# A change to a kernel

A Trainium2 kernel in Tile for eight cores. Each change is traced through the code before it is run; then its result is given, and at the end why.

## The inputs

From the reference program:

~~~python
D_MODEL = 1024
BATCH = 1
SEQ = 2048
DEPTH = 2
N_MIXERS = 2
N_GLA = (DEPTH + 1) // 2
N_POOL = DEPTH // 2
GLA_HEADS = 4
GLA_KD = D_MODEL // 2
GLA_VD = D_MODEL
GLA_DK = GLA_KD // GLA_HEADS
GLA_DV = GLA_VD // GLA_HEADS
GLA_GATE_RANK = 16
GLA_GATE_NORMALIZER = 16.0
GLA_CHUNK = 64
GLA_IN = 2 * GLA_KD + 2 * GLA_VD + GLA_GATE_RANK
POOL_EXPAND = 2
POOL_WIDTH = POOL_EXPAND * D_MODEL
POOL_WINDOWS = (2, 4, 8, 16)
POOL_GROUPS = len(POOL_WINDOWS)
POOL_GW = POOL_WIDTH // POOL_GROUPS
DEEPNORM_ALPHA = (2.0 * DEPTH) ** 0.25
DEEPNORM_BETA = (8.0 * DEPTH) ** -0.25
LN_EPS = 1e-5
RMS_EPS = 1e-6
kernel_name = "gla_pool_interleaved_deepnorm"
_drawn_inputs = setup_float32
def setup_float32(seed: int = 0) -> dict:
    key = jax.random.key(0)
    ks = jax.random.split(key, 16)
    f32 = jnp.float32
    nrm = lambda k, s, sc: (jax.random.normal(k, s, f32) * sc)
    return {
        "x": jax.random.normal(ks[0], (BATCH, SEQ, D_MODEL), f32),
        "gla_w_in": nrm(ks[1], (N_GLA, D_MODEL, GLA_IN), D_MODEL ** -0.5),
        "gla_w_gk": nrm(ks[2], (N_GLA, GLA_GATE_RANK, GLA_KD), GLA_GATE_RANK ** -0.5),
        "gla_b_gk": nrm(ks[3], (N_GLA, GLA_KD), 0.02),
        "gla_norm_w": 1.0 + nrm(ks[4], (N_GLA, GLA_DV), 0.02),
        "gla_w_out": nrm(ks[5], (N_GLA, GLA_VD, D_MODEL), GLA_VD ** -0.5 * DEEPNORM_BETA),
        "pool_w_in": nrm(ks[6], (N_POOL, D_MODEL, 2 * POOL_WIDTH), D_MODEL ** -0.5),
        "pool_w_grp": nrm(ks[7], (N_POOL, POOL_GROUPS, POOL_GW, POOL_GW), POOL_GW ** -0.5),
        "pool_b_grp": nrm(ks[8], (N_POOL, POOL_GROUPS, POOL_GW), 0.02),
        "pool_scale": 1.0 + nrm(ks[9], (N_POOL, POOL_WIDTH), 0.02),
        "pool_w_out": nrm(ks[10], (N_POOL, POOL_WIDTH, D_MODEL), POOL_WIDTH ** -0.5 * DEEPNORM_BETA),
        "ln_g": 1.0 + nrm(ks[11], (DEPTH, D_MODEL), 0.02),
        "ln_b": nrm(ks[12], (DEPTH, D_MODEL), 0.02),
    }
def setup_float32(seed=0):
    import zlib
    import numpy as np
    out = dict(_drawn_inputs(seed))
    spreads = {}
    factors = {'gla_b_gk': 8.0, 'gla_norm_w': 8.0, 'pool_b_grp': 8.0, 'pool_scale': 8.0}
    for name, (base, spread) in spreads.items():
        noise = np.random.default_rng([zlib.crc32(name.encode()), seed]).standard_normal(out[name].shape)
        drawn = base * np.exp(spread * noise) if base else spread * noise
        out[name] = __import__('jax').numpy.asarray(drawn.astype(out[name].dtype))
    for name, factor in factors.items():
        out[name] = (out[name] * factor).astype(out[name].dtype)
    return out
def setup_inputs():
    return {k: jnp.asarray(v).astype(jnp.bfloat16) for k, v in setup_float32(0).items()}
~~~

## The kernel

This version passes the check below.

~~~python
import ml_dtypes
import numpy as np
import concourse.bass as bass
import concourse.tile as tile
from concourse import mybir
from concourse.libnrt import (
    TRN2_NUM_CORES_PER_NODE,
    PhysicalAddress,
    get_dma_mask_from_physical,
    logical_to_physical_core_id,
)
BF = mybir.dt.bfloat16
F32 = mybir.dt.float32
ACT = mybir.ActivationFunctionType
ALU = mybir.AluOpType
T = 256
ALPHA = 4.0 ** 0.25
WINS = (2, 4, 8, 16)
GROUPS = [list(range(8))]
NODE = TRN2_NUM_CORES_PER_NODE
SYNC_DEP = mybir.DependencyInfo(mybir.DependencyClass.Sync, mybir.DependencyReason.DATA)
def input_shard_spec():
    return {"x": (None, ("core_a", "core_b", "hbm"), None)}
def _same_numbering():
    a = [logical_to_physical_core_id(i, 0, trn_type="TRN2") for i in range(NODE)]
    b = [logical_to_physical_core_id(i, 1, trn_type="TRN2") for i in range(NODE)]
    return a == b
def _target(arm, rank, n_engines, first=0):
    lg = arm.logical - arm.logical % 8 + rank
    phys = logical_to_physical_core_id(lg, arm.node_id_4, trn_type="TRN2")
    pa = PhysicalAddress.from_phys(phys)
    mask = get_dma_mask_from_physical(arm.pa.phys, phys)
    eng = [e for e in range(16) if mask >> e & 1][first:first + n_engines]
    assert len(eng) == n_engines, (hex(mask), n_engines)
    return dict(pid=pa.pnc, routing_id=pa.rid, dma_engine_mask=sum(1 << e for e in eng))
def _tables():
    band = np.zeros((8, 128, 4, 160), np.float32)
    band1 = np.zeros((128, 4, 128), np.float32)
    for r in range(8):
        for g, w in enumerate(WINS):
            for t in range(144):
                cnt = min(r * T + t + 1, w)
                for s in range(max(0, t - w + 1), min(t, 127) + 1):
                    band[r, s, g, t] += 1.0 / cnt
                if t < 128:
                    band[r, t, g, t] -= 1.0
            if r > 0:
                for t in range(16):
                    for s in range(t - w + 1, 0):
                        band[r, 16 + s, g, 144 + t] += 1.0 / w
    for g, w in enumerate(WINS):
        for t in range(128):
            for s in range(max(0, t - w + 1), t + 1):
                band1[s, g, t] += 1.0 / w
            band1[t, g, t] -= 1.0
    ident = np.eye(128, dtype=np.float32)
    caus = (np.arange(128)[:, None] <= np.arange(128)[None, :]).astype(np.float32)
    bf = ml_dtypes.bfloat16
    blob = np.concatenate([caus, band1.reshape(128, 512)], axis=1)
    p = np.arange(128)
    fold = [(p[:, None] % n == p[None, :] % n) for n in (64, 32)]
    fold += [(p[:, None] // n == np.arange(128 // n)[None, :]).repeat(6 * n // 32, axis=1) for n in (64, 32)]
    return np.concatenate(fold, axis=1).astype(np.float32), band.reshape(8, 128, 640).astype(bf), blob.astype(bf), ident.astype(bf)
def kernel(tc, ins, outs):
    nc = tc.nc
    out = outs[0]
    fold_np, band_np, blob_np, id_np = _tables()
    fold_d = nc.inline_tensor(fold_np, name="fold_c")
    band_d = nc.inline_tensor(band_np, name="band_c")
    blob_d = nc.inline_tensor(blob_np, name="blob_c")
    id_d = nc.inline_tensor(id_np, name="id_c")
    ARMS = NODE if _same_numbering() else 4 * NODE
    from contextlib import ExitStack
    with ExitStack() as st:
        sb = st.enter_context(tc.sbuf_pool(name="sb", bufs=1))
        wp = st.enter_context(tc.sbuf_pool(name="wp", bufs=2))
        wr = st.enter_context(tc.sbuf_pool(name="wr", bufs=6))
        ps = st.enter_context(tc.psum_pool(name="ps", bufs=8))
        pa_cm = tc.sbuf_pool(name="pa", bufs=1)
        pa = pa_cm.__enter__()
        def P(shape, dt=F32, name="ps"):
            return ps.tile(shape, dt, name=name, tag="ps")
        def ring(shape, name):
            return wr.tile(shape, BF, name=name, tag="ring")
        big = []
        def load(out_ap, in_ap, depth=3, after=()):
            d = nc.sync.dma_start(out=out_ap, in_=in_ap)
            if len(big) >= depth:
                tc.add_manual_dep(d.ins, big[-depth].ins.name, SYNC_DEP, reason="pace the weight loads")
            for i in after:
                tc.add_manual_dep(d.ins, i.name, SYNC_DEP, reason="an exchange goes first")
            big.append(d)
            return d
        def last_broadcast():
            return [i for i in nc.cur_bb.bb.instructions if "RemoteDMABroadcast" in type(i).__name__][-1]
        win = ins["gla_w_in"][0]
        x_in = ins["x"][0]
        pin = ins["pool_w_in"][0]
        LNEXP = "natural_log_exp_and_others"
        x_sb = sb.tile([128, 2, 1024], BF, name="x_sb")
        for t in range(2):
            nc.sync.dma_start(out=x_sb[:, t, :], in_=x_in[t * 128:(t + 1) * 128, :])
        ident = sb.tile([128, 128], BF, name="ident")
        nc.scalar.dma_start(out=ident[:], in_=id_d[:, :])
        wlr = sb.tile([128, 8, 16], BF, name="wlr")
        nc.scalar.dma_start(out=wlr[:], in_=win[:, 3072:3088].rearrange("(k p) n -> p k n", p=128))
        wgk = sb.tile([17, 512], BF, name="wgk")
        nc.scalar.dma_start(out=wgk[0:16, :], in_=ins["gla_w_gk"][0])
        nc.gpsimd.dma_start(out=wgk[16:17, :], in_=ins["gla_b_gk"][0:1, :])
        wv = ring([128, 8, 1024], "wv")
        vw = [slice(0, 256), slice(256, 512), slice(512, 1024)]
        for i, c in enumerate(vw):
            load(wv[:, :, c], win[:, 1024 + c.start:1024 + c.stop].rearrange("(k p) n -> p k n", p=128), depth=8)
        lrT = sb.tile([17, T], BF, name="lrT")
        nc.gpsimd.memset(lrT[:], 1.0)
        wqk = ring([128, 8, 1024], "wqk")
        wq = wqk[:, :, 0:512]
        wk = wqk[:, :, 512:1024]
        load(wk, win[:, 512:1024].rearrange("(k p) n -> p k n", p=128))
        wg = ring([128, 8, 1024], "wg")
        for h in range(2):
            load(wg[:, :, h * 512:(h + 1) * 512],
                 win[:, 2048 + h * 512:2560 + h * 512].rearrange("(k p) n -> p k n", p=128))
        load(wq, win[:, 0:512].rearrange("(k p) n -> p k n", p=128))
        pid = nc.sync.partition_id()
        grp = pid // 2
        half = pid % 2
        wfx = ring([128, 4, 4, 512], "wfx")
        wus, wgs, wuT, wfm = (wfx[:, i] for i in range(4))
        psb = sb.tile([128, 512], BF, name="psb")
        nc.sync.dma_start(out=psb[:], in_=ins["pool_scale"][0:1, bass.ds(grp * 512, 512)].broadcast_to([128, 512]))
        blob = sb.tile([128, 640], BF, name="blob")
        nc.sync.dma_start(out=blob[:], in_=blob_d[:, :])
        caus = blob[:, 0:128].bitcast(mybir.dt.uint16)
        band1 = blob[:, 128:640].rearrange("p (g c) -> p g c", g=4)
        bandt = sb.tile([128, 640], BF, name="bandt")
        nc.sync.dma_start(out=bandt[:], in_=band_d[bass.ds(pid, 1), :, :].rearrange("o p c -> p (o c)"))
        band = bandt[:].rearrange("p (g c) -> p g c", g=4)
        small = sb.tile([128, 128], BF, name="small")
        nc.gpsimd.memset(small[:], 0.0)
        vecs = [("gla_norm_w", ins["gla_norm_w"][0], 2),
                ("ln_g0", ins["ln_g"][0], 8), ("ln_b0", ins["ln_b"][0], 8),
                ("bgrp", ins["pool_b_grp"][0].rearrange("g w -> (g w)"), 16),
                ("pscale", ins["pool_scale"][0], 16)]
        off = {}
        o = 0
        for nme, ap, n in vecs:
            off[nme] = o
            nc.gpsimd.dma_start(out=small[o:o + n, :], in_=ap.rearrange("(a b) -> a b", b=128))
            o += n
        nsm = o
        cols = sb.tile([128, 64], F32, name="cols")
        def col(nme, i):
            return cols[:, off[nme] + i:off[nme] + i + 1]
        ones = sb.tile([128, 128], BF, name="ones")
        nc.gpsimd.memset(ones[:], 1.0 / 256.0)
        eps6 = sb.tile([128, 4], F32, name="eps6")
        nc.gpsimd.memset(eps6[:, 0:1], 1e-6)
        nc.gpsimd.memset(eps6[:, 1:2], 1e-5)
        g1a = wp.tile([128, 1024], BF, name="g1a", tag="gb")
        b1a = wp.tile([128, 1024], BF, name="b1a", tag="gb")
        mine = pa.tile([128, 8, 132], BF, name="mine")
        nc.gpsimd.memset(mine[:, :, 130:132], 0.0)
        pre = pa.tile([128, 8, 128], BF, name="pre")
        nc.gpsimd.memset(pre[:, 0, :], 0.0)
        sT = pa.tile([128, 4, 3, 128], BF, name="sT")
        nc.gpsimd.memset(sT[:], 0.0)
        ms = tc.manual_schedule(engines={mybir.EngineType.PE, mybir.EngineType.DVE, mybir.EngineType.Activation})
        ms.__enter__()
        nc.scalar.preload_act_table_set(LNEXP)
        xT = sb.tile([128, 8, T], BF, name="xT", tag="xT")
        for t in range(2):
            ts = slice(t * 128, (t + 1) * 128)
            for kh in range(2):
                pt = P([128, 4, 128], BF)
                for k in range(4):
                    nc.tensor.transpose(pt[:, k, :], x_sb[:, t, (kh * 4 + k) * 128:(kh * 4 + k + 1) * 128], ident[:])
                if kh:
                    nc.scalar.activation(xT[:, 4:8, ts], pt[:], ACT.Copy)
                else:
                    nc.vector.tensor_copy(xT[:, 0:4, ts], pt[:])
        v = pa.tile([128, 2, 1024], BF, name="v")
        def vstage(pieces, t):
            c0 = pieces[0].start
            pv = P([128, 512])
            for c in pieces:
                for k in range(8):
                    nc.tensor.matmul(pv[:, c.start - c0:c.stop - c0], lhsT=xT[:, k, t * 128:(t + 1) * 128], rhs=wv[:, k, c],
                                     start=(k == 0), stop=(k == 7))
            nc.scalar.activation(v[:, t, c0:c0 + 512], pv[:], ACT.Copy)
        plr = P([16, T])
        for k in range(8):
            nc.tensor.matmul(plr[:], lhsT=wlr[:, k, :], rhs=xT[:, k, :], start=(k == 0), stop=(k == 7))
        nc.vector.tensor_copy(lrT[0:16, :], plr[:])
        vstage(vw[0:2], 0)
        gx = pa.tile([128, 4, T], F32, name="gx", tag="e4", bufs=3)
        ga = pa.tile([128, 4, T], F32, name="ga", tag="e4", bufs=3)
        bc = pa.tile([128, 4, T], F32, name="bc", tag="e4", bufs=3)
        pgs = []
        for hp in range(2):
            pg = P([128, 2, T])
            pgs.append(pg)
            for j in range(2):
                h = hp * 2 + j
                nc.tensor.matmul(pg[:, j, :], lhsT=wgk[:, h * 128:(h + 1) * 128], rhs=lrT[:], start=True, stop=True)
        for hp in range(2):
            pg = pgs[hp]
            hs = slice(hp * 2, hp * 2 + 2)
            nc.scalar.activation(ga[:, hs], pg[:], ACT.Abs)
            nc.vector.tensor_scalar(gx[:, hs], pg[:], 0.0, None, op0=ALU.min)
        for hp in range(2):
            hs = slice(hp * 2, hp * 2 + 2)
            nc.scalar.activation(ga[:, hs], ga[:, hs], ACT.Exp, scale=-1.0)
            nc.scalar.activation(ga[:, hs], ga[:, hs], ACT.Ln, bias=1.0)
            for j in range(2):
                h = hp * 2 + j
                nc.vector.tensor_tensor_scan(bc[:, h, :], gx[:, h, :], ga[:, h, :], 0.0, op0=ALU.add, op1=ALU.subtract)
        bc4 = bc[:].rearrange("p h (c s) -> p h c s", c=2)
        sc = sb.tile([128, 6, 4], F32, name="sc")
        cen = bc4[:, :, :, 63]
        last = bc[:, :, T - 1]
        cenb = sb.tile([128, 4, 2], F32, name="cenb")
        nc.vector.tensor_copy(cenb[:], cen)
        nc.vector.tensor_copy(sc[:, 5, :], last)
        nc.vector.tensor_tensor(bc4, bc4, cenb[:].unsqueeze(3).broadcast_to([128, 4, 2, 128]), op=ALU.subtract)
        nc.vector.tensor_copy(sc[:, 0:2, :].rearrange("p a h -> p h a"), cenb[:])
        nc.vector.tensor_tensor(sc[:, 2, :], sc[:, 5, :], sc[:, 0, :], op=ALU.subtract)
        nc.vector.tensor_tensor(sc[:, 3, :], sc[:, 5, :], sc[:, 1, :], op=ALU.subtract)
        nc.vector.tensor_tensor(sc[:, 4, :], sc[:, 1, :], sc[:, 0, :], op=ALU.subtract)
        EA = pa.tile([128, 4, 2, 128], F32, name="EA", tag="e4", bufs=3)
        EI = pa.tile([128, 4, 2, 128], F32, name="EI", tag="e4", bufs=3)
        for hs in (slice(0, 2), slice(2, 4)):
            nc.scalar.activation(EI[:, hs], bc4[:, hs], ACT.Exp, scale=-1.0 / 16.0)
        nc.scalar.activation(sc[:], sc[:], ACT.Exp, scale=1.0 / 16.0)
        nc.scalar.activation(EA[:], bc4, ACT.Exp, scale=1.0 / 16.0)
        vstage(vw[0:2], 1)
        vstage(vw[2:3], 0)
        vstage(vw[2:3], 1)
        kA = pa.tile([128, 4, T], BF, name="kA")
        kC = pa.tile([128, 4, T], BF, name="kC", tag="c2", bufs=2)
        def kstage(hp):
            pk = P([128, 2, T])
            for j in range(2):
                h = hp * 2 + j
                for k in range(8):
                    nc.tensor.matmul(pk[:, j, :], lhsT=wk[:, k, h * 128:(h + 1) * 128], rhs=xT[:, k, :],
                                     start=(k == 0), stop=(k == 7))
            nc.vector.tensor_tensor(kA[:, hp * 2:hp * 2 + 2, :], pk[:],
                                    EI[:, hp * 2:hp * 2 + 2].rearrange("p h c s -> p h (c s)"), op=ALU.mult)
            for j in range(2):
                h = hp * 2 + j
                for c in range(2):
                    nc.vector.tensor_scalar(kC[:, h, c * 128:(c + 1) * 128], kA[:, h, c * 128:(c + 1) * 128],
                                            sc[:, 2 + c, h:h + 1], None, op0=ALU.mult)
        qA = pa.tile([128, 4, 2, 128], BF, name="qA")
        qBC = {}
        pqs = {}
        def qstage(hp):
            pq = P([128, 2, 2, 128])
            pqs[hp] = pq
            for j in range(2):
                h = hp * 2 + j
                for k in range(8):
                    nc.tensor.matmul(pq[:, j].rearrange("p a b -> p (a b)"), lhsT=wq[:, k, h * 128:(h + 1) * 128],
                                     rhs=xT[:, k, :], start=(k == 0), stop=(k == 7))
        def qpost(hp):
            qB, qC = qBC["B"], qBC["C"]
            nc.vector.scalar_tensor_tensor(qA[:, hp * 2:hp * 2 + 2], pqs[hp][:], float(128 ** -0.5),
                                           EA[:, hp * 2:hp * 2 + 2], op0=ALU.mult, op1=ALU.mult)
            nc.vector.tensor_copy(qB[:, hp * 2:hp * 2 + 2, 0], qA[:, hp * 2:hp * 2 + 2, 0])
            for j in range(2):
                h = hp * 2 + j
                nc.vector.tensor_scalar(qB[:, h, 1], qA[:, h, 1], sc[:, 4, h:h + 1], None, op0=ALU.mult)
                for c in range(2):
                    nc.vector.tensor_scalar(qC[:, h, c], qA[:, h, c], sc[:, c, h:h + 1], None, op0=ALU.mult)
        pc = P([128, 128], BF)
        nc.tensor.transpose(pc[:], small[:], ident[:])
        nc.vector.tensor_copy(cols[:, 0:nsm], pc[:, 0:nsm])
        sg = pa.tile([128, 8, T], BF, name="sg")
        def gstage(gp):
            pgg = P([128, 2, T])
            for j in range(2):
                f = gp * 2 + j
                for k in range(8):
                    nc.tensor.matmul(pgg[:, j, :], lhsT=wg[:, k, f * 128:(f + 1) * 128], rhs=xT[:, k, :],
                                     start=(k == 0), stop=(k == 7))
            nc.scalar.activation(sg[:, gp * 2:gp * 2 + 2, :], pgg[:], ACT.Silu)
        kstage(0)
        kstage(1)
        gstage(0)
        kN = pa.tile([128, 2, 4, 128], BF, name="kN", tag="c2", bufs=2)
        for c in range(2):
            pt = P([128, 4, 128], BF)
            for h in range(4):
                nc.tensor.transpose(pt[:, h, :], kC[:, h, c * 128:(c + 1) * 128], ident[:])
            if c:
                nc.scalar.activation(kN[:, c], pt[:], ACT.Copy)
            else:
                nc.vector.tensor_copy(kN[:, c], pt[:])
        qBC["B"] = pa.tile([128, 4, 2, 128], BF, name="qB")
        qBC["C"] = pa.tile([128, 4, 2, 128], BF, name="qC", tag="c2", bufs=2)
        qB, qC = qBC["B"], qBC["C"]
        gstage(1)
        m42 = mine[:].rearrange("p (h a) c -> p h a c", a=2)
        dec = sc[:, 5, :].unsqueeze(2).broadcast_to([128, 4, 2])
        nc.vector.tensor_copy(m42[:, :, :, 128], dec)
        nc.vector.tensor_tensor(m42[:, :, :, 129], dec, m42[:, :, :, 128], op=ALU.subtract)
        for hp in range(2):
            pS = P([128, 2, 256])
            for j in range(2):
                h = hp * 2 + j
                for c in range(2):
                    nc.tensor.matmul(pS[:, j, :], lhsT=kN[:, c, h, :], rhs=v[:, c, h * 256:(h + 1) * 256],
                                     start=(c == 0), stop=(c == 1))
            src = pS[:].rearrange("p a (b c) -> p (a b) c", b=2)
            dst = mine[:, hp * 4:(hp + 1) * 4, 0:128]
            if hp:
                mined = nc.vector.tensor_copy(dst, src)
            else:
                nc.scalar.activation(dst, src, ACT.Copy)
        recv = pa.tile([128, 8, 132], BF, name="recv")
        with tc.collective(replica_groups=GROUPS, shared_outs=[recv[:]], sems=1, stream="st1") as cc:
            inc = cc.remote_dma_broadcast_einops(recv[:], mine[:], remote_sem=cc.sems[0], rearrange="R p S f -> S p R f")
            cc.wait_inc(cc.sems[0], inc, acquire=[recv[:]])
        st1 = last_broadcast()
        load(wus, pin[bass.ds(half * 512, 512), bass.ds(grp * 512, 512)].rearrange("(k p) n -> p k n", p=128))
        load(wgs, ins["pool_w_grp"][0][bass.ds(grp, 1), :, :].rearrange("o (k p) d -> p (o k) d", p=128))
        wo = ring([128, 8, 1024], "wo")
        for h in range(4):
            wol = load(wo[:, h * 2:h * 2 + 2, :],
                       ins["gla_w_out"][0][h * 256:(h + 1) * 256, :].rearrange("(k p) n -> p k n", p=128), depth=3,
                       after=[mined.ins])
        nc.sync.dma_start(out=g1a[:], in_=ins["ln_g"][0:1, :].broadcast_to([128, 1024]))
        nc.sync.dma_start(out=b1a[:], in_=ins["ln_b"][0:1, :].broadcast_to([128, 1024]))
        gstage(2)
        gstage(3)
        nc.scalar.preload_act_table_set(LNEXP)
        nc.vector.tensor_tensor(wgs, wgs, psb[:].unsqueeze(1).broadcast_to([128, 4, 512]), op=ALU.mult)
        D8 = sb.tile([128, 8], F32, name="D8")
        Sf = pa.tile([128, 8, 128], F32, name="Sf", tag="e4", bufs=3)
        nc.vector.tensor_tensor(D8[:], recv[:, :, 128], recv[:, :, 129], op=ALU.add)
        prev = recv[:, 0, 0:128]
        for r in range(1, 7):
            nc.vector.scalar_tensor_tensor(Sf[:, r + 1], prev, D8[:, r:r + 1], recv[:, r, 0:128], op0=ALU.mult, op1=ALU.add)
            prev = Sf[:, r + 1]
        nc.scalar.activation(pre[:, 1, :], recv[:, 0, 0:128], ACT.Copy)
        nc.scalar.activation(pre[:, 2:5, :], Sf[:, 2:5, :], ACT.Copy)
        nc.vector.tensor_copy(pre[:, 5:8, :], Sf[:, 5:8, :])
        Sb = pa.tile([128, 8, 128], BF, name="Sb")
        with tc.collective(replica_groups=GROUPS, shared_outs=[Sb[:]], sems=1, stream="st2") as cc:
            inc = cc.remote_dma_broadcast_einops(Sb[:], pre[:], remote_sem=cc.sems[0], rearrange="R p S f -> S p R f")
            cc.wait_inc(cc.sems[0], inc, acquire=[Sb[:]])
        st2 = last_broadcast()
        sgn = sg
        for d in range(2):
            nc.vector.tensor_scalar(sgn[:].rearrange("p (h d) t -> p d h t", d=2)[:, d],
                                    sg[:].rearrange("p (h d) t -> p d h t", d=2)[:, d], col("gla_norm_w", d), None,
                                    op0=ALU.mult)
        for k2 in range(2):
            pt = P([128, 2, 4, 128], BF)
            for kk in range(2):
                for c in range(4):
                    nc.tensor.transpose(pt[:, kk, c, :], wus[:, k2 * 2 + kk, c * 128:(c + 1) * 128], ident[:])
            nc.scalar.activation(wuT[:, :, k2 * 256:(k2 + 1) * 256].rearrange("p c (a k) -> p a c k", a=2), pt[:], ACT.Copy)
        qstage(0)
        qpost(0)
        qstage(1)
        qpost(1)
        def scores(h):
            psc = P([128, 3, 128])
            nc.tensor.matmul(psc[:, 0:2].rearrange("p a b -> p (a b)"), lhsT=kA[:, h, 0:128],
                             rhs=qB[:, h].rearrange("p a b -> p (a b)"), start=True, stop=True)
            nc.tensor.matmul(psc[:, 2], lhsT=kA[:, h, 128:256], rhs=qA[:, h, 1], start=True, stop=True)
            nc.vector.copy_predicated(sT[:, h, 0], caus, psc[:, 0])
            nc.vector.copy_predicated(sT[:, h, 2], caus, psc[:, 2])
            nc.vector.tensor_copy(sT[:, h, 1], psc[:, 1])
        for kk in range(4):
            if kk == 2:
                for h in range(4):
                    scores(h)
            pw = P([128, 512])
            for c in range(4):
                nc.tensor.matmul(pw[:], lhsT=wuT[:, c, kk * 128:(kk + 1) * 128], rhs=wgs[:, c, :],
                                 start=(c == 0), stop=(c == 3))
            nc.scalar.activation(wfm[:, kk, :], pw[:], ACT.Copy)
        wf = [pa.tile([128, 8, 2, 512], BF, name="wf%d" % p) for p in range(2)]
        with tc.collective(replica_groups=GROUPS, shared_outs=[wf[0][:], wf[1][:]], sems=2, stream="wf") as cc:
            for p in range(2):
                inc = cc.remote_dma_broadcast_einops(wf[p][:].rearrange("p r k d -> p r (k d)"),
                                                     wfm[:, 2 * p:2 * p + 2, :].rearrange("p k d -> p (k d)"),
                                                     remote_sem=cc.sems[p], repeat="R p f -> S p R f")
                if p == 0:
                    bwf = last_broadcast()
                    tc.add_manual_dep(bwf, wol.ins.name, SYNC_DEP, reason="the GLA weights go first")
                    tc.add_manual_dep(bwf, st2.name, SYNC_DEP, reason="the states go first")
            gone = nc.gpsimd.memset(eps6[:, 2:3], 0.0)
            tc.keep_in_program_order(gone)
            for p in range(2):
                cc.wait_inc(cc.sems[p], inc, acquire=[wf[p][:]])
        wz = [ring([128, 8, 1024], "wz0"), ring([128, 8, 1024], "wz1")]
        for h in range(4):
            load(wz[h // 2][:, :, (h % 2) * 512:(h % 2 + 1) * 512],
                 pin[:, 2048 + h * 512:2048 + (h + 1) * 512].rearrange("(k p) n -> p k n", p=128), depth=2,
                 after=[gone.ins])
        wpo = [ring([128, 8, 1024], "wpo0"), ring([128, 8, 1024], "wpo1")]
        for h in range(4):
            load(wpo[h // 2][:, (h % 2) * 4:(h % 2) * 4 + 4, :],
                 ins["pool_w_out"][0][h * 512:(h + 1) * 512, :].rearrange("(k p) n -> p k n", p=128), depth=2)
        uhx = ring([128, 8192], "uhx")
        u = uhx[:, 0:4096].rearrange("p (t c) -> p t c", t=2)
        halo = uhx[:, 4096:6144]
        x1a = uhx[:, 6144:8192].rearrange("p (t c) -> p t c", t=2)
        gat = [ring([128, 8, 1024], "gat0"), ring([128, 8, 1024], "gat1")]
        bsc = sb.tile([128, 16], F32, name="bsc")
        nc.gpsimd.tensor_tensor(bsc[:], cols[:, off["bgrp"]:off["bgrp"] + 16], cols[:, off["pscale"]:off["pscale"] + 16],
                                op=ALU.mult)
        oG = pa.tile([128, 8, T], BF, name="oG", tag="e4", bufs=3)
        pos, sqs, ogs = {}, {}, {}
        def ostage(h):
            po = P([128, 2, T])
            pos[h] = po
            for d in range(2):
                vs = slice(h * 256 + d * 128, h * 256 + (d + 1) * 128)
                nc.tensor.matmul(po[:, d, :], lhsT=v[:, 0, vs], rhs=sT[:, h, 0:2].rearrange("p a b -> p (a b)"),
                                 start=True, stop=False)
                nc.tensor.matmul(po[:, d, 128:256], lhsT=v[:, 1, vs], rhs=sT[:, h, 2], start=False, stop=False)
                nc.tensor.matmul(po[:, d, :], lhsT=Sb[:, h * 2 + d, :],
                                 rhs=qC[:, h].rearrange("p a b -> p (a b)"), start=False, stop=True)
            sq = wp.tile([128, 2, T], BF, name="sq")
            sqs[h] = sq
            nc.scalar.activation(sq[:], po[:], ACT.Square)
            og = wp.tile([128, 2, T], F32, name="og", tag="r")
            ogs[h] = og
            nc.vector.tensor_tensor(og[:], po[:], sgn[:, h * 2:h * 2 + 2, :], op=ALU.mult)
        def rstage(h):
            pss = P([128, T])
            for d in range(2):
                nc.tensor.matmul(pss[:], lhsT=ones[:], rhs=sqs[h][:, d, :], start=(d == 0), stop=(d == 1))
            rs = wp.tile([128, T], F32, name="rs")
            nc.scalar.activation(rs[:], pss[:], ACT.Ln, bias=eps6[:, 0:1])
            nc.scalar.activation(rs[:], rs[:], ACT.Exp, scale=-0.5)
            nc.vector.tensor_tensor(oG[:, h * 2:h * 2 + 2, :], ogs[h][:], rs[:].unsqueeze(1).broadcast_to([128, 2, T]),
                                    op=ALU.mult)
        ostage(0)
        ostage(1)
        rstage(0)
        ostage(2)
        rstage(1)
        ostage(3)
        rstage(2)
        def rstd_of(bs, n):
            mv = wp.tile([128, 4], F32, name="mv")
            nc.vector.bn_aggr(mv[:, 0:2], bs[:, 0:n].rearrange("p a b -> p (a b)"))
            nc.scalar.activation(mv[:, 2:3], mv[:, 1:2], ACT.Ln, bias=eps6[:, 1:2])
            nc.scalar.activation(mv[:, 3:4], mv[:, 2:3], ACT.Exp, scale=-0.5)
            return mv
        x1T = sb.tile([128, 8, T], BF, name="x1T", tag="xT")
        rr = []
        outs1 = []
        for t in range(2):
            outs1.append((wp.tile([128, 1024], F32, name="r", tag="r"), wp.tile([128, 4, 6], F32, name="bs"),
                          [P([128, 512]), P([128, 512])]))
        def outmm(t, kns):
            for k, n in kns:
                nc.tensor.matmul(outs1[t][2][n][:], lhsT=oG[:, k, t * 128:(t + 1) * 128], rhs=wo[:, k, n * 512:(n + 1) * 512],
                                 start=(k == 0), stop=(k == 7))
        def lnstage(t, r, bs, py):
            for n in range(2):
                nc.vector.scalar_tensor_tensor(r[:, n * 512:(n + 1) * 512], x_sb[:, t, n * 512:(n + 1) * 512], ALPHA,
                                               py[n][:], op0=ALU.mult, op1=ALU.add)
                nc.vector.bn_stats(bs[:, n, :], r[:, n * 512:(n + 1) * 512])
            mv = rstd_of(bs, 2)
            xh = wp.tile([128, 1024], BF, name="xh")
            for n in range(2):
                cs = slice(n * 512, (n + 1) * 512)
                nc.vector.tensor_scalar(xh[:, cs], r[:, cs], mv[:, 0:1], mv[:, 3:4], op0=ALU.subtract, op1=ALU.mult)
            rr.append(xh)
        def x1stage(t):
            xh = rr[t]
            pts = [P([128, 4, 128], BF), P([128, 4, 128], BF)]
            for k in range(8):
                nc.tensor.transpose(pts[k // 4][:, k % 4, :], xh[:, k * 128:(k + 1) * 128], ident[:])
            for kk in range(4):
                k = kk
                nc.vector.tensor_scalar(x1T[:, k, t * 128:(t + 1) * 128], pts[0][:, kk, :], col("ln_g0", k), col("ln_b0", k),
                                        op0=ALU.mult, op1=ALU.add)
                k = 4 + kk
                nc.scalar.activation(x1T[:, k, t * 128:(t + 1) * 128], pts[1][:, kk, :], ACT.Identity,
                                     scale=col("ln_g0", k), bias=col("ln_b0", k))
            nc.gpsimd.tensor_tensor(x1a[:, t], xh[:], g1a[:], op=ALU.mult)
            nc.gpsimd.tensor_tensor(x1a[:, t], x1a[:, t], b1a[:], op=ALU.add)
        pus = {}
        def ustage(t, n, halves=(0, 1)):
            for p in halves:
                if p == 0:
                    pus[t, n] = P([128, 512])
                pu = pus[t, n]
                for i in range(4):
                    k = (i % 2) * 4 + i // 2 + 2 * p
                    nc.tensor.matmul(pu[:], lhsT=x1T[:, k, t * 128:(t + 1) * 128], rhs=wf[p][:, n * 2 + k // 4, k % 2, :],
                                     start=(p == 0 and i == 0), stop=(p == 1 and i == 3))
                if p == 1:
                    if n % 2:
                        nc.vector.tensor_copy(u[:, t, n * 512:(n + 1) * 512], pu[:])
                    else:
                        nc.scalar.activation(u[:, t, n * 512:(n + 1) * 512], pu[:], ACT.Copy)
        outmm(0, [(k, n) for k in (0, 1) for n in range(2)])
        rstage(3)
        outmm(0, [(k, n) for k in (2, 3) for n in range(2)])
        outmm(1, [(0, 0)])
        outmm(0, [(4, 0), (5, 0), (4, 1), (6, 0), (7, 0), (5, 1), (6, 1), (7, 1)])
        lnstage(0, *outs1[0])
        outmm(1, [(k, 0) for k in range(1, 8)] + [(k, 1) for k in range(7)])
        x1stage(0)
        outmm(1, [(7, 1)])
        lnstage(1, *outs1[1])
        for n in range(4):
            ustage(0, n, (0,))
        ustage(0, 0, (1,))
        ustage(0, 1, (1,))
        x1stage(1)
        ustage(0, 2, (1,))
        ustage(0, 3, (1,))
        for n in range(4):
            ustage(1, n)
        g2 = wp.tile([128, 1024], BF, name="g2", tag="gb")
        b2 = wp.tile([128, 1024], BF, name="b2", tag="gb")
        pa_cm.__exit__(None, None, None)
        pb = st.enter_context(tc.sbuf_pool(name="pb", bufs=1, reuse_waits="tile"))
        TILES = [(0, 64), (64, 64), (128, 64), (192, 32), (224, 32)]
        fold = pb.tile([128, 304], F32, name="fold")
        nc.sync.dma_start(out=fold[:], in_=fold_d[:, :])
        ai = pb.tile([128, 128], BF, name="ai")
        nc.gpsimd.tensor_scalar(ai[:], ident[:], ALPHA, None, op0=ALU.mult)
        x1x = []
        for j, (t0, n) in enumerate(TILES):
            w = 8 * n
            if n == 32:
                continue
            x1x.append(pb.tile([128, w], BF, name="x1x%d" % j))
            for a in range(128 // n):
                blk = slice(a * n, (a + 1) * n)
                cs = slice(a * w, (a + 1) * w)
                nc.sync.dma_start(out=x1x[j][blk, :], in_=x1a[t0 % 128:t0 % 128 + n, t0 // 128, cs])
        gb = {}
        for n, o in ((64, 0), (32, 512)):
            w = 8 * n
            gb[n] = (g2[:, o:o + w], b2[:, o:o + w])
            for a in range(128 // n):
                blk = slice(a * n, (a + 1) * n)
                for d, src in zip(gb[n], (ins["ln_g"], ins["ln_b"])):
                    nc.sync.dma_start(out=d[blk, :], in_=src[1:2, a * w:(a + 1) * w].broadcast_to([n, w]))
        nc.gpsimd.memset(halo, 0.0)
        with tc.collective(replica_groups=GROUPS, shared_outs=[halo], sems=1, stream="halo") as cc:
            for arm in tc.SwitchCoreId([mybir.EngineType.Pool], n=ARMS):
                cc.remote_dma(halo[0:16, :], u[112:128, 1, :], remote_sem=cc.sems[0],
                              **_target(arm, (arm.logical + 1) % 8, 4))
            cc.wait_inc(cc.sems[0], 4, acquire=[halo])
        sz = pb.tile([128, 16, T], BF, name="sz")
        yT = pb.tile([128, 16, T], BF, name="yT")
        def zstage(f2):
            pz = P([128, 2, T])
            for j in range(2):
                f = f2 * 2 + j
                for k in range(8):
                    nc.tensor.matmul(pz[:, j, :], lhsT=wz[f // 8][:, k, (f % 8) * 128:(f % 8 + 1) * 128], rhs=x1T[:, k, :],
                                     start=(k == 0), stop=(k == 7))
            nc.scalar.activation(sz[:, f2 * 2:f2 * 2 + 2, :], pz[:], ACT.Silu)
        def bandstage(f2):
            pp = P([128, 2, T])
            for j in range(2):
                f = f2 * 2 + j
                g = f // 4
                fs = slice(f * 128, (f + 1) * 128)
                nc.tensor.matmul(pp[:, j, 0:144], lhsT=u[:, 0, fs], rhs=band[:, g, 0:144], start=True, stop=False,
                                 skip_group_check=True)
                nc.tensor.matmul(pp[:, j, 128:256], lhsT=u[:, 1, fs], rhs=band1[:, g, :], start=False, stop=False,
                                 skip_group_check=True)
                nc.tensor.matmul(pp[:, j, 0:16], lhsT=halo[:, fs], rhs=band[:, g, 144:160], start=False, stop=True,
                                 skip_group_check=True)
            for j in range(2):
                f = f2 * 2 + j
                nc.vector.scalar_tensor_tensor(yT[:, f, :], pp[:, j, :], bsc[:, f:f + 1], sz[:, f, :],
                                               op0=ALU.add, op1=ALU.mult)
        for i in range(8):
            zstage(i)
            if i >= 4:
                bandstage(2 * (i - 4))
                if i < 7:
                    bandstage(2 * (i - 4) + 1)
        bandstage(7)
        nc.scalar.preload_act_table_set(LNEXP)
        views = [gat[j // 2][(j % 2) * 64:(j % 2) * 64 + n] for j, (t0, n) in enumerate(TILES[:3])]
        views += [gat[1][64:96], gat[1][96:128]]
        for g in gat:
            nc.gpsimd.memset(g[:].bitcast(F32), 0.0)
        yos = [pb.tile([128, 8 * n], BF, name="yo%d" % j) for j, (t0, n) in enumerate(TILES)]
        rs, bst = [], []
        def piece(j, c0, cw, mid=None):
            t0, n = TILES[j]
            w = 8 * n
            py = P([128, cw])
            if n == 32:
                for a in range(4):
                    nc.tensor.matmul(py[a * n:(a + 1) * n, :], lhsT=ai[:, t0 % 128:t0 % 128 + n],
                                     rhs=x1a[:, 1, a * w:(a + 1) * w], start=True, stop=False, skip_group_check=True)
            for k in range(16):
                if mid and k == (0, 12, 12, 10, 13)[j]:
                    mid()
                for a in range(128 // n):
                    cs = slice(a * w + c0, a * w + c0 + cw)
                    nc.tensor.matmul(py[a * n:(a + 1) * n, :], lhsT=yT[:, k, t0:t0 + n], rhs=wpo[k // 8][:, k % 8, cs],
                                     start=(k == 0 and n == 64), stop=(k == 15), skip_group_check=True)
            return py
        def post(j, c0, cw, py, i):
            if TILES[j][1] == 32:
                sums[j] = py
                nc.vector.bn_stats(bst[j][:, i, :], py[:])
                return
            nc.vector.scalar_tensor_tensor(rs[j][:, c0:c0 + cw], x1x[j][:, c0:c0 + cw], ALPHA, py[:],
                                           op0=ALU.mult, op1=ALU.add)
            nc.vector.bn_stats(bst[j][:, i, :], rs[j][:, c0:c0 + cw])
        pms, mbs, sums = {}, {}, {}
        def spread(j):
            n = TILES[j][1]
            parts = 128 // n
            m = 256 if n == 64 else 280
            c = 6 * n // 32
            mb = mbs[j] = wp.tile([128, parts, c], F32, name="mb%d" % n)
            nc.vector.tensor_tensor(mb[:], fold[:, m:m + parts * c].rearrange("p (a c) -> p a c", c=c),
                                    bst[j][:].rearrange("p a b -> p (a b)").unsqueeze(1).broadcast_to([128, parts, c]),
                                    op=ALU.mult)
        def swap(j):
            n = TILES[j][1]
            o = 0 if n == 64 else 128
            pms[j] = P([128, 24])
            nc.tensor.matmul(pms[j][:], lhsT=fold[:, o:o + 128], rhs=mbs[j][:].rearrange("p a b -> p (a b)"),
                             start=True, stop=True)
        mvs = {}
        def centre(j):
            mv = mvs[j] = wp.tile([128, 4], F32, name="mv")
            nc.vector.bn_aggr(mv[:, 0:2], pms[j][:])
            nc.scalar.activation(mv[:, 2:3], mv[:, 1:2], ACT.Ln, bias=eps6[:, 1:2])
            nc.scalar.activation(mv[:, 3:4], mv[:, 2:3], ACT.Exp, scale=-0.5)
            nc.vector.scalar_tensor_tensor(rs[j][:], sums.get(j, rs[j])[:], mv[:, 0:1], gb[TILES[j][1]][0], op0=ALU.subtract, op1=ALU.mult)
        def finish(j):
            nc.vector.scalar_tensor_tensor(yos[j][:], rs[j][:], mvs[j][:, 3:4], gb[TILES[j][1]][1],
                                           op0=ALU.mult, op1=ALU.add)
        sent = {}
        def gather(j):
            t0, n = TILES[j]
            view = views[j]
            w = 8 * n
            parts = 128 // n
            cuts = 2 if n == 64 else 1
            with tc.collective(replica_groups=GROUPS, shared_outs=[view[:, 1:8, :]], sems=cuts + 1, stream="gat%d" % j) as cc:
                for arm in tc.SwitchCoreId([mybir.EngineType.Pool], n=ARMS):
                    rank = arm.logical % 8
                    if not rank:
                        cc.wait_entry_barrier(synchronizes=[view[:, 1:8, :]])
                    for a in range(parts if rank else 0):
                        cc.remote_dma(view[:, rank, a * w:(a + 1) * w], yos[j][a * n:(a + 1) * n, :],
                                      remote_sem=cc.sems[a * cuts // parts], local_sem=cc.sems[cuts], **_target(arm, 0, 8))
                    if rank:
                        sent[j, arm.logical] = lambda cc=cc: cc.wait_inc(cc.sems[cuts], 8 * parts, block_collective=True,
                                                                         acquire_for_writing=[yos[j][:]])
                        for i in (j - 1, j)[0 if j else 1:2 if j == len(TILES) - 1 else 1]:
                            sent[i, arm.logical]()
                    for a in range(0 if rank else cuts):
                        d = 1024 // cuts
                        cc.wait_inc(cc.sems[a], 7 * 8 * parts // cuts, acquire=[view[:, 1:8, a * d:(a + 1) * d]])
        def store(j):
            t0, n = TILES[j]
            view = views[j]
            w = 8 * n
            for a in range(128 // n):
                nc.scalar.activation(view[:, 0, a * w:(a + 1) * w], yos[j][a * n:(a + 1) * n, :], ACT.Copy)
            with tc.If(pid == 0):
                d = 512 if n == 64 else 1024
                for c in range(0, 1024, d):
                    nc.sync.dma_start(out=out[0].rearrange("(r p) c -> p r c", r=8)[t0:t0 + n, :, c:c + d],
                                      in_=view[:, :, c:c + d])
        for j, (t0, n) in enumerate(TILES):
            npc = n // 32
            rs.append(wp.tile([128, 8 * n], F32, name="r%d" % j, tag="r"))
            bst.append(wp.tile([128, npc, 6], F32, name="bst"))
            for i in range(npc):
                first = j and i == 0
                py = piece(j, i * 256, 256, mid=(lambda: swap(j - 1)) if first else None)
                if first:
                    centre(j - 1)
                    if j < 4:
                        finish(j - 1)
                        gather(j - 1)
                        store(j - 1)
                post(j, i * 256, 256, py, i)
            spread(j)
        finish(j - 1)
        gather(j - 1)
        swap(j)
        centre(j)
        store(j - 1)
        finish(j)
        gather(j)
        store(j)
        ms.__exit__(None, None, None)
~~~

## The check

Each version is built for the chip and then run in the instruction-level simulator with its race detector on. The run must end, and the outputs must be finite and agree with the reference within bounds. A version can fail by a data race, a semaphore race, a deadlock, NaN or inf, wrong values, a read of memory that it has not written, or a refusal by the build. The simulator fills memory that was never written with NaN and refuses most reads of bytes that still belong to an earlier tile. Tile gives a tile its slot at its first write; tiles of one tag take their slots in the order in which the code first writes them, while other ready work may be reordered; a deadlock over slots is found when the kernel is built.

## Change 1, to the kernel above

~~~diff
--- before.py
+++ after.py
@@ -510,9 +510,9 @@
         outmm(1, [(0, 0)])
         outmm(0, [(4, 0), (5, 0), (4, 1), (6, 0), (7, 0), (5, 1), (6, 1), (7, 1)])
         lnstage(0, *outs1[0])
-        outmm(1, [(k, 0) for k in range(1, 8)] + [(k, 1) for k in range(7)])
+        outmm(1, [(k, 0) for k in range(1, 8)] + [(k, 1) for k in range(6)])
         x1stage(0)
-        outmm(1, [(7, 1)])
+        outmm(1, [(6, 1), (7, 1)])
         lnstage(1, *outs1[1])
         for n in range(4):
             ustage(0, n, (0,))
@@ -620,22 +620,16 @@
             nc.vector.scalar_tensor_tensor(rs[j][:, c0:c0 + cw], x1x[j][:, c0:c0 + cw], ALPHA, py[:],
                                            op0=ALU.mult, op1=ALU.add)
             nc.vector.bn_stats(bst[j][:, i, :], rs[j][:, c0:c0 + cw])
-        pms, mbs, sums = {}, {}, {}
-        def spread(j):
-            n = TILES[j][1]
-            parts = 128 // n
-            m = 256 if n == 64 else 280
-            c = 6 * n // 32
-            mb = mbs[j] = wp.tile([128, parts, c], F32, name="mb%d" % n)
-            nc.vector.tensor_tensor(mb[:], fold[:, m:m + parts * c].rearrange("p (a c) -> p a c", c=c),
-                                    bst[j][:].rearrange("p a b -> p (a b)").unsqueeze(1).broadcast_to([128, parts, c]),
-                                    op=ALU.mult)
+        pms, sums = {}, {}
         def swap(j):
             n = TILES[j][1]
             o = 0 if n == 64 else 128
+            c = 6 * n // 32
             pms[j] = P([128, 24])
-            nc.tensor.matmul(pms[j][:], lhsT=fold[:, o:o + 128], rhs=mbs[j][:].rearrange("p a b -> p (a b)"),
-                             start=True, stop=True)
+            for a in range(128 // n):
+                blk = slice(a * n, (a + 1) * n)
+                nc.tensor.matmul(pms[j][:, a * c:(a + 1) * c], lhsT=fold[blk, o:o + 128],
+                                 rhs=bst[j][blk].rearrange("p a b -> p (a b)"), start=True, stop=True, skip_group_check=True)
         mvs = {}
         def centre(j):
             mv = mvs[j] = wp.tile([128, 4], F32, name="mv")
@@ -694,7 +688,6 @@
                         gather(j - 1)
                         store(j - 1)
                 post(j, i * 256, 256, py, i)
-            spread(j)
         finish(j - 1)
         gather(j - 1)
         swap(j)
~~~

### Trace

1. Hunks in order.
 - Hunk 1: `outmm(1, ...)` loses `(6, 1)` before `x1stage(0)`; it is issued after, ahead of `(7, 1)`. It touches `outs1[1][2][1]`, `oG`, `wo`.
 - Hunk 2: `spread`, `mbs` and the tags `mb64`/`mb32` go. `swap` now issues one matmul per block `a`, with `lhsT=fold[blk, o:o + 128]`, `rhs=bst[j][blk]`, into columns `a*c:(a+1)*c` of `pms[j]`.
 - Hunk 3: the call `spread(j)` goes.

2. Hunk 1: does any accumulation break? For t=1, n=1 the order was k=0..6, then the transposes, then k=7. It is now k=0..5, the transposes, then 6 and 7. `start=(k == 0)` and `stop=(k == 7)` stay first and last. The transposes in `x1stage(0)` write `pts`, two other `P` tiles, and each `P` tile has its own bank. `oG` k=6 and k=7 belong to head 3, written by `rstage(3)`, which stands earlier. `lnstage(1, ...)` follows both matmuls. Slot order of tag `ps` does not change, because `outs1[1][2][1]` is first written at k=0. This closes.

3. Do the new shapes agree? For n=64: `c = 6 * 64 // 32` = 12, two blocks, columns 0:12 and 12:24. `bst[j]` is [128, 2, 6], so `rhs` is [64, 12]; `lhsT` is [64, 128]; the output is [128, 12]. For n=32: `c` = 6, four blocks, columns 0:6, 6:12, 12:18, 18:24. `bst[j]` is [128, 1, 6], `rhs` is [32, 6], `lhsT` is [32, 128] at o=128. All 24 columns that `bn_aggr(mv[:, 0:2], pms[j][:])` reads are written. Operands are fp32 on both sides, as before.

4. Are the values the same? `fold[p, m] = (p % n == m % n)`. Restricted to block a, exactly one row, p = a*n + m % n, is one for column m. So output row m, columns of a, holds `bst[a*n + m%n]`. The old version multiplied by the mask `p // n == a` and summed over all 128 rows, which gives the same numbers. Arithmetic closes.

5. Does the repeated `start=True` spoil anything? Each block is a one-matmul group on disjoint columns. The Trainium skill, under PSUM, says that `first_mm` clears bits over the whole bank and not the data. The earlier columns therefore keep their results, and nothing is accumulated onto them later. In program order this is sound; an overlap of the matmuls in time is a different question, taken in step 8.

6. Lifetime of `bst`: tag `bst` in `wp`, two slots. `bst[j-1]` is now read by `swap(j-1)`, run from `mid` inside `piece(j, 0, 256)`, while `bst[j]` is first written in the `post` after that piece. `bst[j+1]` needs the slot of `bst[j-1]`, whose last readers were issued one round earlier. For j=4 the final `swap(j)` stands after the loop, and no later `bst` tile exists. No slot cycle is made.

7. Waits lost with `spread`: the DVE multiply used to sit between `bn_stats` and the PE. The matmul now reads `bst[j][blk]` directly, and Tile tracks that read against the `bn_stats` writes of the same tile. Both `bst[j][:, i, :]` writes (i=0,1 for n=64) are issued before `swap`. For j=0, `mid` fires at k=0 only when `first` is true, so never for j=0; for j=1 at k=12 it calls `swap(0)`. The data is there. The columns of `fold` from 256 on are merely unread.

8. Where do the new matmuls sit in the array? The stationary and moving operands start at partition a*n. For j=0: block 0 uses partitions 0..63, block 1 uses 64..127. The Trainium skill's TensorE page takes the row part of the tile position from where `lhsT`/`rhs` start in SBUF, at 0/32/64/96. So the starts are legal, and the two matmuls occupy different row groups: rows 0-63 and rows 64-127. For j=3 and j=4 there are four: 0, 32, 64, 96. Both matmuls of j=0 write output partitions 0..127, all four quadrants, in the one bank of `pms[0]`.
 - Question: what orders the second write after the first? Both are on PE, back to back, with no instruction of another engine between them, and they name disjoint columns. Issue order on the queue is all there is. On the TensorE page, matmuls on different row groups run concurrently, with starts about 4 ns apart; completion order does not prevent overlap.
 - The Trainium skill's PSUM page says different row tiles must not access one PSUM bank at the same time, that software must synchronise them, and that two such writes into one bank × quadrant raise `PSUM_COLLISION` from four fp32 columns per matmul. Here there are 12 or 6 columns, above that.
 - Disjoint columns do not help, since the rule goes by bank × quadrant, not by address.

9. Does Tile close it by itself? Its bank tracking serialises pairs from two different engines; two TensorE instructions get queue order only, which is documented as enough except across row tiles. `pms[j] = P([128, 24])` is one tile, hence one bank, for all blocks. `skip_group_check=True` touches only the group check and adds no wait. No semaphore wait is printed in between. The suspicion stands: an unordered bank conflict in `swap(0)`, and again in every later `swap`.

10. Had the old code this pattern? The `piece` matmuls for 64- and 32-row tiles share a bank too, but their contraction is over all 128 partitions and they differ in output partitions, thus column tiles in different quadrants, which are allowed. The old `swap` was a single K=128 matmul. So the row-tiled writes into one bank are new here. Against the neighbours, `piece`'s matmuls at k=11 and k=12 write another bank, so only the blocks of `swap` conflict among themselves.

11. Weighing: hunk 1, shapes, values and tile lifetimes close. The one fault is met at `swap(0)`, on any schedule, because the two matmuls are adjacent on PE in different row tiles and share the bank of `pms[0]`. A race detector that follows PSUM banks should report it before any output is compared. What remains open is whether the detector covers row tiles within one engine; if it does not, the numbers would come out right. The forecast is a PSUM bank conflict.

Verdict before the run: it fails with a data race (chance of passing: 17 in 100).

### Result

The version failed with a data race.

~~~text
concourse.bass_interp.WorkerRaceCondition: Worker process crashed during simulation: 2 (exit code 1), 3 (exit code 1), 4 (exit code 1), 5 (exit code 1), 6 (exit code 1), 7 (exit code 1)
Worker 2 raised bass_rust.PsumBankConflict: PSUM bank conflict (core 1): PE WRITE(ps_1756) and the earlier PE WRITE(ps_1756) both use PSUM bank 0, partitions 0-31, and nothing orders them: the earlier instruction is PE instruction #1339 and engine PE is only synchronized with PE instructions through #1290. PSUM collision: two Tensor Engine matmuls from different row tiles (stationary operands at SBUF partitions 0 and 64, tiling mode 64x128) write the same PSUM bank quadrant (partitions 0-127 and 0-127) without ordering. The PE array runs different row tiles of one tiling mode concurrently; on  [cut]
Prior Instruction I-1757 :  PE Matmult wait:S[DVE_88]>=124 out=[dt.float32@ps_1756_set:[[24, 128], [1, 12]]] in=[dt.float32@bst_1658_set:[[12, 64], [1, 12]], dt.float32@fold_888_set:[[304, 64], [1, 128]]] start_tensor_calc=True stop_tensor_calc=True tile_size=(64, 128) tile_position=(0, 0)  layer=timed_kernel
Current Instruction I-1758 :  PE Matmult out=[dt.float32@ps_1756_set+12:[[24, 128], [1, 12]]] in=[dt.float32@bst_1658_set+768:[[12, 64], [1, 12]], dt.float32@fold_888_set+19456:[[304, 64], [1, 128]]] start_tensor_calc=True stop_tensor_calc=True tile_size=(64, 128) tile_position=(64, 0)  update:S[PE_88]+=26 layer=timed_kernel
Prior Instruction Traceback:
File "kernel.py", line 683, in kernel
py = piece(j, i * 256, 256, mid=(lambda: swap(j - 1)) if first else None)
File "kernel.py", line 609, in piece
mid()
File "kernel.py", line 683, in <lambda>
py = piece(j, i * 256, 256, mid=(lambda: swap(j - 1)) if first else None)
~~~

## Why change 1 failed

Another version passed the same check. Against the failing version:

~~~diff
--- before.py
+++ after.py
@@ -530,6 +530,8 @@
         TILES = [(0, 64), (64, 64), (128, 64), (192, 32), (224, 32)]
         fold = pb.tile([128, 304], F32, name="fold")
         nc.sync.dma_start(out=fold[:], in_=fold_d[:, :])
+        foldb = pb.tile([128, 128], BF, name="foldb")
+        nc.gpsimd.tensor_copy(foldb[:], fold[:, 0:128])
         ai = pb.tile([128, 128], BF, name="ai")
         nc.gpsimd.tensor_scalar(ai[:], ident[:], ALPHA, None, op0=ALU.mult)
         x1x = []
@@ -620,16 +622,32 @@
             nc.vector.scalar_tensor_tensor(rs[j][:, c0:c0 + cw], x1x[j][:, c0:c0 + cw], ALPHA, py[:],
                                            op0=ALU.mult, op1=ALU.add)
             nc.vector.bn_stats(bst[j][:, i, :], rs[j][:, c0:c0 + cw])
-        pms, sums = {}, {}
+        pms, mbs, sums = {}, {}, {}
+        def spread(j):
+            n = TILES[j][1]
+            parts = 128 // n
+            m = 256 if n == 64 else 280
+            c = 6 * n // 32
+            mb = mbs[j] = wp.tile([128, parts, c], F32, name="mb%d" % n)
+            nc.vector.tensor_tensor(mb[:], fold[:, m:m + parts * c].rearrange("p (a c) -> p a c", c=c),
+                                    bst[j][:].rearrange("p a b -> p (a b)").unsqueeze(1).broadcast_to([128, parts, c]),
+                                    op=ALU.mult)
+            if n == 64:
+                hi, lo = (wp.tile([128, 24], BF, name=nme) for nme in ("mbh", "mbl"))
+                m24 = mb[:].rearrange("p a b -> p (a b)")
+                nc.vector.tensor_copy(hi[:], m24)
+                nc.vector.tensor_tensor(lo[:], m24, hi[:], op=ALU.subtract)
+                mbs[j] = (hi, lo)
         def swap(j):
             n = TILES[j][1]
             o = 0 if n == 64 else 128
-            c = 6 * n // 32
             pms[j] = P([128, 24])
-            for a in range(128 // n):
-                blk = slice(a * n, (a + 1) * n)
-                nc.tensor.matmul(pms[j][:, a * c:(a + 1) * c], lhsT=fold[blk, o:o + 128],
-                                 rhs=bst[j][blk].rearrange("p a b -> p (a b)"), start=True, stop=True, skip_group_check=True)
+            if n == 64:
+                for i in range(2):
+                    nc.tensor.matmul(pms[j][:], lhsT=foldb[:], rhs=mbs[j][i][:], start=(i == 0), stop=(i == 1))
+                return
+            nc.tensor.matmul(pms[j][:], lhsT=fold[:, o:o + 128], rhs=mbs[j][:].rearrange("p a b -> p (a b)"),
+                             start=True, stop=True)
         mvs = {}
         def centre(j):
             mv = mvs[j] = wp.tile([128, 4], F32, name="mv")
@@ -688,6 +706,7 @@
                         gather(j - 1)
                         store(j - 1)
                 post(j, i * 256, 256, py, i)
+            spread(j)
         finish(j - 1)
         gather(j - 1)
         swap(j)
~~~

`swap` issues one matmul per block: `lhsT=fold[blk, o:o + 128]`, `rhs=bst[j][blk]`. With n = 64 the blocks start at SBUF partitions 0 and 64, so the PE runs them as different row tiles, `tile_position=(0, 0)` and `(64, 0)`, mode 64x128. Both write partitions 0-127 of the one bank of `pms[j]`: columns 0-11, then 12-23.

I-1757 waits for the DVE statistics. I-1758 follows with no wait, and only queue order separates the two. The deciding rule stands in the message and on the Trainium skill's PSUM page: different row tiles of one tiling mode run concurrently and must not write one bank × quadrant unordered. Disjoint columns do not help. The traceback passes through `mid`, and mode 64x128 limits it to `swap(0)`, `swap(1)` or `swap(2)`; likely `swap(0)`.

The repair brings back `spread`, whose mask puts zeros outside each row's own block, so `swap` contracts over all 128 partitions. For n = 64 its two matmuls use the whole array, one row tile, and accumulate `hi` and `lo` in queue order; for n = 32 there is one matmul. The row tiles are gone, so this cures the fault.

A run on a chip would be harmed too: the skill page measured error 1004 for such writes from four fp32 columns per matmul, and these have 12 (not run here).

The trace in hindsight. The cause was reached in step 8 and completed in step 9: operands at partitions 0 and 64, one bank, queue order only. Recounting bears out 12 columns per block for n = 64, 6 for n = 32, and the 24 columns filled. The open doubt of step 11, whether the detector covers row tiles within one engine, is settled: it does, and names both PE writes. Its remark that the numbers would otherwise come out right was a guess that the run does not test. The claim that the four-block swaps conflict too is not run, since the message shows a 64-row pair. No second fault was named.

To carry over. When one full-contraction matmul is split into matmuls over partition blocks, check whether their operands start in different row tiles of one tiling mode and their outputs share a PSUM bank and quadrant; disjoint columns and PE queue order do not make that safe.
